# A change to a kernel

A Trainium2 kernel in Tile. Each change is traced through the code before it is run; then its result is given, and at the end why.

## The reference

~~~python
import math
import jax, jax.numpy as jnp
from jax import lax
import numpy as np
D_MODEL = 1024
BATCH = 1
SEQ = 1024
DEPTH = 1
EPS = 1e-6
Q_BLOCK = 128
H_A = 8
QK_NOPE = 128
QK_ROPE = 64
V_DIM = 128
Q_LORA = 256
KV_LORA = 128
ROPE_THETA = 10000.0
H_B = 16
KV_B = 4
GROUP = H_B // KV_B
HD_B = 64
WINDOW = 128
NUM_BUCKETS = 32
MAX_DISTANCE = 128
D_FF = 2816
CONV_W = 3
W_IN_SIZES = (Q_LORA, KV_LORA + QK_ROPE, H_B * HD_B, KV_B * HD_B, KV_B * HD_B, D_MODEL, D_MODEL)
W_IN_COLS = sum(W_IN_SIZES)
W_IN_SPLITS = tuple(int(s) for s in np.cumsum(W_IN_SIZES)[:-1])
kernel_name = "hybrid_mla_swa_gated_convffn_encoder"
def rms_norm(x, g):
    xf = x.astype(jnp.float32)
    y = xf * lax.rsqrt(jnp.mean(xf * xf, axis=-1, keepdims=True) + EPS)
    return (y * g.astype(jnp.float32)).astype(x.dtype)
def apply_rope(x, positions):
    half = QK_ROPE // 2
    inv_freq = ROPE_THETA ** (-jnp.arange(half, dtype=jnp.float32) / half)
    ang = positions.astype(jnp.float32)[:, None] * inv_freq[None, :]
    cos = jnp.cos(ang)[None, :, None, :]
    sin = jnp.sin(ang)[None, :, None, :]
    xf = x.astype(jnp.float32)
    x1, x2 = xf[..., :half], xf[..., half:]
    out = jnp.concatenate([x1 * cos - x2 * sin, x2 * cos + x1 * sin], axis=-1)
    return out.astype(x.dtype)
def t5_bucket(rel):
    nb = NUM_BUCKETS // 2
    max_exact = nb // 2
    base = (rel > 0).astype(jnp.int32) * nb
    n = jnp.abs(rel)
    nf = jnp.maximum(n, 1).astype(jnp.float32)
    large = max_exact + (jnp.log(nf / max_exact) / math.log(MAX_DISTANCE / max_exact)
                         * (nb - max_exact)).astype(jnp.int32)
    large = jnp.minimum(large, nb - 1)
    return base + jnp.where(n < max_exact, n, large)
def mla_branch(q_lat, kv_lat, positions, q_a_norm_g, w_q_b, kv_a_norm_g, w_kv_b):
    B, S, _ = q_lat.shape
    q = (rms_norm(q_lat, q_a_norm_g) @ w_q_b).reshape(B, S, H_A, QK_NOPE + QK_ROPE)
    q = jnp.concatenate([q[..., :QK_NOPE], apply_rope(q[..., QK_NOPE:], positions)], axis=-1)
    c_kv, k_rope = kv_lat[..., :KV_LORA], kv_lat[..., KV_LORA:]
    kv = (rms_norm(c_kv, kv_a_norm_g) @ w_kv_b).reshape(B, S, H_A, QK_NOPE + V_DIM)
    k_nope, v = kv[..., :QK_NOPE], kv[..., QK_NOPE:]
    k_rope = apply_rope(k_rope[:, :, None, :], positions)
    k = jnp.concatenate([k_nope, jnp.broadcast_to(k_rope, (B, S, H_A, QK_ROPE))], axis=-1)
    scale = 1.0 / math.sqrt(QK_NOPE + QK_ROPE)
    nblk = S // Q_BLOCK
    qb = q.reshape(B, nblk, Q_BLOCK, H_A, QK_NOPE + QK_ROPE).transpose(1, 0, 2, 3, 4)
    def attend(q_blk):
        s = jnp.einsum('bqhd,bkhd->bhqk', q_blk, k, preferred_element_type=jnp.float32) * scale
        p = jax.nn.softmax(s, axis=-1).astype(v.dtype)
        return jnp.einsum('bhqk,bkhd->bqhd', p, v)
    o = lax.map(attend, qb)
    return o.transpose(1, 0, 2, 3, 4).reshape(B, S, H_A * V_DIM)
def window_branch(q, k, v, rel_bias, sinks):
    B, S, _ = q.shape
    q = q.reshape(B, S, KV_B, GROUP, HD_B)
    k = k.reshape(B, S, KV_B, HD_B)
    v = v.reshape(B, S, KV_B, HD_B)
    pad = ((0, 0), (WINDOW, WINDOW), (0, 0), (0, 0))
    kp = jnp.pad(k, pad)
    vp = jnp.pad(v, pad)
    span = Q_BLOCK + 2 * WINDOW
    a = jnp.arange(Q_BLOCK, dtype=jnp.int32)[:, None]
    c = jnp.arange(span, dtype=jnp.int32)[None, :]
    rel = c - WINDOW - a
    in_band = jnp.abs(rel) <= WINDOW
    bias = rel_bias[t5_bucket(rel)].astype(jnp.float32)
    bias = bias.transpose(2, 0, 1).reshape(KV_B, GROUP, Q_BLOCK, span)
    sink = sinks.astype(jnp.float32).reshape(1, KV_B, GROUP, 1, 1)
    scale = 1.0 / math.sqrt(HD_B)
    nblk = S // Q_BLOCK
    qb = q.reshape(B, nblk, Q_BLOCK, KV_B, GROUP, HD_B).transpose(1, 0, 2, 3, 4, 5)
    def attend(args):
        q_blk, n = args
        start = n * Q_BLOCK
        k_blk = lax.dynamic_slice_in_dim(kp, start, span, axis=1)
        v_blk = lax.dynamic_slice_in_dim(vp, start, span, axis=1)
        key_pos = start - WINDOW + c
        valid = in_band & (key_pos >= 0) & (key_pos < S)
        s = jnp.einsum('bqhgd,bkhd->bhgqk', q_blk, k_blk,
                       preferred_element_type=jnp.float32) * scale + bias
        s = jnp.where(valid, s, -1e30)
        sink_col = jnp.broadcast_to(sink, (B, KV_B, GROUP, Q_BLOCK, 1))
        p = jax.nn.softmax(jnp.concatenate([s, sink_col], axis=-1), axis=-1)[..., :span]
        return jnp.einsum('bhgqk,bkhd->bqhgd', p.astype(v_blk.dtype), v_blk)
    o = lax.map(attend, (qb, jnp.arange(nblk, dtype=jnp.int32)))
    return o.transpose(1, 0, 2, 3, 4, 5).reshape(B, S, H_B * HD_B)
def conv_ffn(h, w_up, conv_w, conv_b, w_down):
    u = h @ w_up
    up = jnp.pad(u, ((0, 0), (1, 1), (0, 0)))
    u = up[:, :-2] * conv_w[0] + up[:, 1:-1] * conv_w[1] + up[:, 2:] * conv_w[2] + conv_b
    g, val = u[..., :D_FF], u[..., D_FF:]
    return (jax.nn.silu(g) * val) @ w_down
def setup_inputs(seed: int = 0) -> dict:
    key = jax.random.key(seed)
    ks = jax.random.split(key, 20)
    f32 = jnp.float32
    L = DEPTH
    def nrm(k, shape, scale):
        return jax.random.normal(k, shape, f32) * scale
    def gain(k, shape):
        return 1.0 + 0.05 * jax.random.normal(k, shape, f32)
    return {
        "x": jax.random.normal(ks[0], (BATCH, SEQ, D_MODEL), f32),
        "positions": jnp.arange(SEQ, dtype=jnp.int32),
        "norm1_g": gain(ks[1], (L, D_MODEL)),
        "w_in": nrm(ks[2], (L, D_MODEL, W_IN_COLS), D_MODEL ** -0.5),
        "q_a_norm_g": gain(ks[3], (L, Q_LORA)),
        "w_q_b": nrm(ks[4], (L, Q_LORA, H_A * (QK_NOPE + QK_ROPE)), Q_LORA ** -0.5),
        "kv_a_norm_g": gain(ks[5], (L, KV_LORA)),
        "w_kv_b": nrm(ks[6], (L, KV_LORA, H_A * (QK_NOPE + V_DIM)), KV_LORA ** -0.5),
        "rel_bias": nrm(ks[7], (NUM_BUCKETS, H_B), 0.5),
        "sinks": nrm(ks[8], (L, H_B), 0.5),
        "w_out": nrm(ks[9], (L, D_MODEL, D_MODEL), D_MODEL ** -0.5),
        "norm2_g": gain(ks[10], (L, D_MODEL)),
        "w_up": nrm(ks[11], (L, D_MODEL, 2 * D_FF), D_MODEL ** -0.5),
        "conv_w": nrm(ks[12], (L, CONV_W, 2 * D_FF), CONV_W ** -0.5),
        "conv_b": nrm(ks[13], (L, 2 * D_FF), 0.02),
        "w_down": nrm(ks[14], (L, D_FF, D_MODEL), D_FF ** -0.5),
        "final_norm_g": gain(ks[15], (D_MODEL,)),
    }
def reference(x, positions, norm1_g, w_in, q_a_norm_g, w_q_b, kv_a_norm_g, w_kv_b, rel_bias,
              sinks, w_out, norm2_g, w_up, conv_w, conv_b, w_down, final_norm_g):
    for l in range(DEPTH):
        h = rms_norm(x, norm1_g[l])
        proj = h @ w_in[l]
        q_lat, kv_lat, q_b, k_b, v_b, gate_a, gate_b = jnp.split(proj, W_IN_SPLITS, axis=-1)
        o_a = mla_branch(q_lat, kv_lat, positions, q_a_norm_g[l], w_q_b[l],
                         kv_a_norm_g[l], w_kv_b[l])
        o_b = window_branch(q_b, k_b, v_b, rel_bias, sinks[l])
        mixed = jax.nn.sigmoid(gate_a) * o_a + jax.nn.sigmoid(gate_b) * o_b
        x = x + mixed @ w_out[l]
        x = x + conv_ffn(rms_norm(x, norm2_g[l]), w_up[l], conv_w[l], conv_b[l], w_down[l])
    return rms_norm(x, final_norm_g)
_drawn_inputs = setup_inputs
def setup_inputs(seed=0):
    import zlib
    import numpy as np
    out = dict(_drawn_inputs(seed))
    spreads = {}
    factors = {'norm1_g': 6.766,
     'q_a_norm_g': 8.0,
     'kv_a_norm_g': 8.0,
     'sinks': 8.0,
     'conv_b': 22.712,
     'norm2_g': 8.0}
    for name, (base, spread) in spreads.items():
        noise = np.random.default_rng([zlib.crc32(name.encode()), seed]).standard_normal(out[name].shape)
        drawn = base * np.exp(spread * noise) if base else spread * noise
        out[name] = __import__('jax').numpy.asarray(drawn.astype(out[name].dtype))
    for name, factor in factors.items():
        out[name] = (out[name] * factor).astype(out[name].dtype)
    return out
~~~

## The kernel

This version passes the check below. Parts that the changes do not touch are left out, as marked.

~~~python
import math
from contextlib import ExitStack
import numpy as np
import concourse.bass as bass
import concourse.tile as tile
from concourse import mybir
from concourse._compat import with_exitstack
from concourse.masks import make_identity
F32 = mybir.dt.float32
BF16 = mybir.dt.bfloat16
F32R = mybir.dt.float32r
I32 = mybir.dt.int32
# ... lines 13 to 15 left out
PSUM = bass.MemoryType.PSUM
P = 128
S = 1024
D = 1024
NT = S // P
KD = D // P
EPS = 1e-6
H_A = 8
NOPE = 128
# ... lines 25 to 32 left out
D_FF = 2816
NF = D_FF // P
SPAN = P + 2 * WINDOW
LAT = Q_LORA + KV_LORA + ROPE
# ... lines 37 to 40 left out
C_GB = C_GA + D
# ... lines 42 to 49 left out
MAGIC = 12582912.0
PI_IN = 3.1415925
def f32(ap):
    return ap.bitcast(F32)
@with_exitstack
def encoder_layer(ctx, tc, x, positions, norm1_g, w_in, q_a_norm_g, w_q_b, kv_a_norm_g, w_kv_b,
                  rel_bias, sinks, w_out, norm2_g, w_up, conv_w, conv_b, w_down, final_norm_g,
                  onehot, freq, out):
    nc = tc.nc
    x, w_in, w_q_b, w_kv_b = x[0], w_in[0], w_q_b[0], w_kv_b[0]
    w_out, w_up, conv_w, w_down, out = w_out[0], w_up[0], conv_w[0], w_down[0], out[0]
    cp = ctx.enter_context(tc.tile_pool(name="cp", bufs=1))
    wp = ctx.enter_context(tc.tile_pool(name="wp", bufs=1))
# ... lines 63 to 69 stand in the diff
    qr_d = [dp.tile([P, H_A, 512], F32, name=f"qr_d{j}") for j in range(2)]
    lat_d = dp.tile([NT, P, Q_LORA + KV_LORA], F32, name="lat_d")
    wqk_d = dp.tile([2, P, H_A, P], F32, name="wqk_d")
    wq_v = w_q_b.rearrange("(k p) (h c) -> p k h c", p=P, c=NOPE + ROPE)
    kv_w = w_kv_b.rearrange("p (h c) -> p h c", c=NOPE + VD)
    def weights(src, a, b, pool=None):
        raw = wp.tile([P, a, b], F32, tag="raw", bufs=2, name="raw")
        nc.sync.dma_start(raw, src)
        n = 4 if pool is None else 1
        hi = (pool or wp).tile([P, a, b], F32R, tag="whi", bufs=n, name="whi")
        lo = (pool or wp).tile([P, a, b], F32R, tag="wlo", bufs=n, name="wlo")
        nc.scalar.copy(hi, raw)
        nc.gpsimd.tensor_tensor(lo, raw, f32(hi), op=ALU.subtract)
        return hi, lo
    def weights4(src, a, b, c):
        raw = wp.tile([P, a, b, c], F32, tag="raw", bufs=2, name="raw")
        for i in range(a):
            nc.sync.dma_start(raw[:, i], src[:, i])
        hi = wp.tile([P, a, b, c], F32R, tag="whi", bufs=4, name="whi")
        lo = wp.tile([P, a, b, c], F32R, tag="wlo", bufs=4, name="wlo")
        nc.scalar.copy(hi, raw)
        nc.gpsimd.tensor_tensor(lo, raw, f32(hi), op=ALU.subtract)
        return hi, lo
    def columns(w, c0, n, pool=None):
        k = w.shape[0] // P
        return weights(w[:, c0:c0 + n].rearrange("(k p) c -> p k c", p=P), k, n, pool)
    def split(hi, lo, src):
        nc.scalar.copy(hi, src)
        nc.vector.tensor_tensor(lo, src, f32(hi), op=ALU.subtract)
    def three(ps, terms):
        n = len(terms)
        for i, (a, b) in enumerate(terms):
            nc.tensor.matmul(ps, a, b, start=(i == 0), stop=(i == n - 1))
# ... lines 103 to 114 left out
    def row(pool, src, n, name):
        t = pool.tile([P, n], F32, name=name)
        nc.sync.dma_start(t, bass.AP(src.tensor, src.offset, [[0, P], [1, n]]))
# ... lines 118 to 120 left out
    cosv = cp.tile([P, NT, hr], F32, name="cosv")
    sinv = cp.tile([P, NT, hr], F32, name="sinv")
    kr = cp.tile([P, NT, ROPE], F32, name="kr")
    c_kr = Q_LORA + KV_LORA
    def rope(dst, src, cs, sn, t1, t2):
        for lo_, sign in ((0, -1.0), (hr, 1.0)):
            a, b = src[..., lo_:lo_ + hr], src[..., hr - lo_:ROPE - lo_]
            nc.vector.tensor_tensor(t1[..., lo_:lo_ + hr], a, cs, op=ALU.mult)
            nc.vector.scalar_tensor_tensor(t2[..., lo_:lo_ + hr], b, sign, sn, op0=ALU.mult, op1=ALU.mult)
        nc.vector.tensor_tensor(dst, t1, t2, op=ALU.add)
# ... lines 131 to 135 left out
    for j in range(2):
        ht_h.append(big([P, KD, 512], f"ht_h{j}"))
        ht_l.append(big([P, KD, 512], f"ht_l{j}"))
    with ExitStack() as p0:
        rp = p0.enter_context(tc.tile_pool(name="rp", bufs=1))
        ps = p0.enter_context(tc.tile_pool(name="ps0", bufs=1, space=PSUM))
        xts = []
        n1row = rp.tile([P, D], F32, name="n1row")
        wl = []
        def load_x(i):
            xts.append(rp.tile([P, D], F32, tag="xt", bufs=4, name="xt"))
            nc.sync.dma_start(xts[i], x[i * P:(i + 1) * P, :])
        def load_wl(j):
            raw = rp.tile([P, 2, LAT], F32, tag="wraw", bufs=4, padded_shape=[P, 2, 512], name="wlraw")
            nc.sync.dma_start(raw, w_in[2 * P * j:2 * P * (j + 1), :LAT].rearrange("(k p) c -> p k c", p=P))
            hi = rp.tile([P, 2, LAT], F32R, name=f"wlhi{j}")
            lo = rp.tile([P, 2, LAT], F32R, name=f"wllo{j}")
            nc.vector.tensor_copy(hi, raw)
            eng = nc.vector if j % 2 else nc.gpsimd
            eng.tensor_tensor(lo, raw, f32(hi), op=ALU.subtract)
            wl.append((hi, lo))
        warm = ps.tile([P, 512], F32, tag="pj", bufs=4, name="warm")
        for _ in range(WARM):
# ... lines 159 to 161 left out
        load_x(0)
        nc.sync.dma_start(n1row, bass.AP(norm1_g.tensor, norm1_g.offset, [[0, P], [1, D]]))
        load_wl(0)
        load_wl(1)
        load_x(1)
        load_wl(2)
        load_wl(3)
        for i in range(2, 4):
            load_x(i)
        def normed(i):
            if i == len(xts):
                load_x(i)
            xt = xts[i]
            tok = slice(i * P, (i + 1) * P)
# ... lines 176 to 180 left out
            pt = ps.tile([P, KD, P], F32, tag="pt", bufs=2, name="pt")
            for k in range(KD):
                nc.tensor.transpose(pt[:, k, :], xt[:, k * P:(k + 1) * P], ident)
            hf, tok = i // 4, slice(i % 4 * P, (i % 4 + 1) * P)
# ... lines 185 to 208 left out
        def absorb_load():
            for src in (wq_v[:, 0, :, :NOPE], wq_v[:, 1, :, :NOPE], kv_w[:, :, :NOPE]):
                raw = rp.tile([P, H_A, NOPE], F32, tag="wraw", bufs=4, name="wqn")
# ... lines 212 to 227 left out
        for i in range(NT):
# ... lines 229 to 239 left out
            tok = slice(i % 4 * P, (i % 4 + 1) * P)
            pj = ps.tile([P, 512], F32, tag="pj", bufs=4, name="pj")
            terms = []
            for k in range(KD):
                wh, wlo = wl[k // 2][0][:, k % 2, :], wl[k // 2][1][:, k % 2, :]
# ... lines 245 to 285 left out
    with ExitStack() as pa:
        ap_ = pa.enter_context(tc.tile_pool(name="ap_", bufs=1, reuse_waits="tile"))
        ps = pa.enter_context(tc.tile_pool(name="psA", bufs=1, space=PSUM, reuse_waits="tile"))
        def project(w, hf, post):
            hi, lo = w()
            pj = ps.tile([P, 512], F32, tag="pj", bufs=3, name="pj")
            tok = slice(hf * 512, (hf + 1) * 512)
# ... lines 293 to 337 left out
        def gates(t, name, c0):
            w = once(c0 + t * P)
            def post(pj, tok):
                hf = tok.start // 512
# ... lines 342 to 351 left out
        def values():
            wv = [columns(w_in[4 * P * j:4 * P * (j + 1)], C_V, KV_B * HD_B) for j in range(2)]
            for i in range(NT):
                tok = slice(i % 4 * P, (i % 4 + 1) * P)
                pj = ps.tile([P, 512], F32, tag="pj", bufs=3, name="pv")
                pv = pj[:, :KV_B * HD_B]
                terms = []
                for k in range(KD):
                    wh, wlo = wv[k // 4][0][:, k % 4, :], wv[k // 4][1][:, k % 4, :]
# ... lines 361 to 365 left out
        def rotated():
            wr = weights4(wq_v[:, :, :, NOPE:], 2, H_A, ROPE)
            def turn(*srcs):
                pt = ps.tile([P, 512], F32, tag="sc", bufs=2, name="ptq")
# ... lines 370 to 389 left out
            def prep(i):
                tok = slice(i * P, (i + 1) * P)
# ... lines 392 to 403 left out
            for i in range(NT):
# ... lines 405 to 408 left out
                terms = []
# ... lines 410 to 443 left out
        def s1(t, n):
# ... lines 445 to 459 left out
            for j in range(2):
                sc = ps.tile([P, 512], F32, tag="sc", bufs=2, name="sc")
                three(sc[:, :w], [(qss[t][j][:, q0], kws[g][0][:, kc]), (qss[t][j][:, q0], kws[g][1][:, kc])])
                nc.vector.tensor_tensor_reduce(
                    out=st[:, j, SPAN - w:SPAN], in0=sc[:, :w], in1=bt[:, j, c0:c0 + w], scale=-1.0,
                    scalar=nsink[:, 2 * t + j:2 * t + j + 1], op0=ALU.add, op1=ALU.min,
# ... lines 466 to 472 left out
        def s2(t, n):
            st = sts.pop((t, n))
            _, nk = around(n)
            w = nk * P
            pt = ps.tile([P, 4, 2, P], F32, tag="pt", bufs=1, name="ptw")
            for c in range(nk):
                for j in range(2):
                    c0 = SPAN - w + c * P
                    nc.tensor.transpose(pt[:, c, j, :], st[:, j, c0:c0 + P], ident)
            pth = ap_.tile([P, 3, 2, P], F32R, tag="pth", bufs=2, name="pth")
            ptl = ap_.tile([P, 3, 2, P], F32R, tag="ptl", bufs=2, name="ptl")
            split(pth[:, :nk], ptl[:, :nk], pt[:, :nk])
            pts_[t, n] = pth, ptl
        def s3(t, n):
            pth, ptl = pts_.pop((t, n))
            lo_k, nk = around(n)
            g = t // 2
            hf, nn = n // 4, n % 4
            if nn == 0:
                obs[t, hf] = ap_.tile([P, 512], F32, tag="ob", bufs=3, name="ob")
            ob = obs[t, hf]
            q0 = slice(nn * P, (nn + 1) * P)
            po = ps.tile([P, 512], F32, tag="po", bufs=1, name="po")
            terms = []
            for c in range(nk):
                v = vw[:, lo_k + c, g, :]
                terms += [(v, pth[:, c]), (v, ptl[:, c])]
            pov = po[:, :2 * P].rearrange("p (j q) -> p j q", q=P)
            three(pov, terms)
            t2 = ap_.tile([HD_B, 2, P], F32, tag="t2", bufs=2, name="t2")
            nc.scalar.copy(t2, pov[HD_B:])
            for j in range(2):
                nc.vector.tensor_tensor(ob[j * HD_B:(j + 1) * HD_B, q0], pov[:HD_B, j], t2[:, j], op=ALU.add)
            if n == NT - 1:
                for hf in range(2):
                    ob = obs.pop((t, hf))
                    nc.vector.tensor_tensor(ob, ob, gts.pop((t, "b", hf)), op=ALU.mult)
                    nc.sync.dma_start(mb_d[t][:, hf * 512:(hf + 1) * 512], ob)
        def drain(gen):
            for _ in gen:
                pass
        rot = rotated()
        next(rot)
        for _ in values():
            next(rot, None)
# ... lines 518 to 524 left out
        def steps():
            for t in range(KD):
                gb, ga = gates(t, "b", C_GB), gates(t, "a", C_GA)
                if t < KD - 1:
                    q_ = queries(t + 1)
                    gens = [gb[0], gb[1], ga[0], q_[0], ga[1], q_[1]]
                    total = 24
                    if t % 4 == 3:
                        gens += keys((t + 1) // 2)
                        total = 32
                else:
                    gens = [gb[0], ga[0], gb[1], ga[1], dense_start()]
                    total = 20
                chain_ = (None for gen in gens for _ in gen)
                done, pos = 0, 0
                for n in range(NT):
                    for stage in range(3):
                        if stage == 0:
                            if n + 1 < NT:
                                s1(t, n + 1)
                            elif t + 1 < KD:
# ... lines 546 to 550 left out
                        elif t > 0:
                            s3(t - 1, NT - 1)
                        pos += 1
                        while done < math.ceil(total * pos / 24):
                            next(chain_, None)
                            done += 1
                    if n == NT - 1:
                        drain(chain_)
                    yield t, n
        todo = steps()
        with tc.manual_schedule(engines={mybir.EngineType.PE}):
            while next(todo) != (KD - 1, MANUAL):
                pass
        drain(todo)
# ... lines 565 to 573 stand in the diff
        lt_h, lt_l = lt["h"], lt["l"]
        scale = 1.0 / math.sqrt(NOPE + ROPE)
        wqk = {}
        qs = {}
        def absorbing(u):
            h = u % H_A
            return weights4(wqk_d.rearrange("k p h c -> p k h c")[:, :, h:h + 4, :], 2, 4, P)
        wqk[0] = absorbing(0)
        def absorbed(u, tag="pj"):
            h, hf = u % H_A, u // H_A
            qh, ql = qs[u] = [bp.tile([P, 512], F32R, tag="q", bufs=4, name="q") for _ in range(2)]
            tok = slice(hf * 512, (hf + 1) * 512)
            if tag == "pj":
                pj = ps.tile([P, 512], F32, tag="pj", bufs=1, name="pjq")
            else:
                pj = ps.tile([P, S], F32, tag="sc", bufs=2, name="pjs")[:, :512]
            terms = []
            for k in range(2):
                wh, wlo = [w[:, k, h % 4] for w in wqk[u // 4]]
                terms += [(wh, lt_h[:, k, tok]), (wh, lt_l[:, k, tok]), (wlo, lt_h[:, k, tok])]
            three(pj, terms)
            split(qh, ql, pj)
        pes = {}
        def scores(i):
# ... lines 598 to 600 left out
            q0 = slice(qt * P, (qt + 1) * P)
            sc = ps.tile([P, S], F32, tag="sc", bufs=2, name="sc")
            for kf in range(2):
                kc = slice(kf * 512, (kf + 1) * 512)
                three(sc[:, kc], [(qh[:, q0], lt_h[:, 2, kc]), (qh[:, q0], lt_l[:, 2, kc]), (ql[:, q0], lt_h[:, 2, kc]),
                                  (qr[:, h, q0], lt_h[:, 3, kc]), (qr[:, h, q0], lt_l[:, 3, kc])])
            nm = cp.tile([P, 1], F32, tag="nmb", bufs=4, name="nmb")
            nc.vector.tensor_reduce(nm, sc, axis=AX.X, op=ALU.max, negate=True)
# ... lines 609 to 611 left out
            pe = pes[i] = bp.tile([P, S], F32, tag="p", bufs=3, name="p")
            nc.scalar.activation(pe, sc, AF.Exp, bias=nms, scale=scale, accum_out=sm)
            ri = cp.tile([P, 1], F32, tag="rib", bufs=4, name="rib")
            nc.vector.reciprocal(ri, sm)
            nc.gpsimd.tensor_tensor(pe, pe, ri.broadcast_to([P, S]), op=ALU.mult)
        pT = {}
        def turned(i):
            u, qt = i // 4, i % 4
            pe = pes.pop(i)
            if qt == 0:
                pT[u] = [[bp.tile([P, 4, 512], F32R, tag="pT", bufs=4, name="pT") for _ in range(2)] for _ in range(2)]
            qq = slice(qt * P, (qt + 1) * P)
            for gk in range(2):
                pt = ps.tile([P, 4, P], F32, tag="pt", bufs=2, name="pt")
                for c in range(4):
                    kcol = (gk * 4 + c) * P
                    nc.tensor.transpose(pt[:, c, :], pe[:, kcol:kcol + P], ident)
                split(pT[u][0][gk][:, :, qq], pT[u][1][gk][:, :, qq], pt)
        ocs = {}
        def weighted(u):
            th, tl = pT.pop(u)
            po = ps.tile([P, 512], F32, tag="po", bufs=1, name="po")
            terms = []
            for gk in range(2):
                for c in range(4):
                    vh, vl = ct[0][:, gk * 4 + c, :], ct[1][:, gk * 4 + c, :]
                    terms += [(vh, th[gk][:, c, :]), (vh, tl[gk][:, c, :]), (vl, th[gk][:, c, :])]
            three(po, terms)
            oh_, ol_ = [bp.tile([P, 512], F32R, tag="oc", bufs=2, name="oc") for _ in range(2)]
            split(oh_, ol_, po)
            ocs[u] = oh_, ol_
        def mixed(u):
            h, hf = u % H_A, u // H_A
            tok = slice(hf * 512, (hf + 1) * 512)
            oh_, ol_ = ocs.pop(u)
            pj = ps.tile([P, 512], F32, tag="pj", bufs=1, name="pjo")
            wh, wlo = wv[0][:, h, :], wv[1][:, h, :]
            three(pj, [(wh, oh_), (wh, ol_), (wlo, oh_)])
            gat = bp.tile([P, 512], F32, tag="gat", bufs=1, name="gat")
            nc.sync.dma_start(gat, ga_d[h][:, tok])
# ... lines 652 to 662 stand in the diff
        cv = craw.rearrange("p (t c) -> p t c", c=KV_LORA)
        nc.sync.dma_start(cv, lat_d.rearrange("t p c -> p t c")[:, :, Q_LORA:])
        ct = [bp.tile([P, NT, KV_LORA], F32R, name=f"ct{j}") for j in range(2)]
        split(ct[0], ct[1], cv)
        wvr = wp.tile([P, H_A, VD], F32, tag="raw", bufs=2, name="wvr")
        nc.sync.dma_start(wvr, kv_w[:, :, NOPE:])
        wv = [bp.tile([P, H_A, VD], F32R, name=f"wv{j}") for j in range(2)]
        nc.scalar.copy(wv[0], wvr)
        nc.gpsimd.tensor_tensor(wv[1], wvr, f32(wv[0]), op=ALU.subtract)
        scores(1)
        ni = H_A * NT
        for i in range(ni):
            u, qt = i // 4, i % 4
            if i + 2 < ni:
                scores(i + 2)
            if qt == 0 and u > 0:
                weighted(u - 1)
            turned(i)
            if qt == 0 and u + 1 < ni // 4:
                absorbed(u + 1)
            if qt == 1 and u > 0:
# ... lines 684 to 703 stand in the diff
        ps = pc.enter_context(tc.tile_pool(name="psC", bufs=1, space=PSUM, reuse_waits="tile"))
        n2row = xp.tile([P, D], F32, name="n2row")
        cwr = cc.tile([2 * NF, 4, P], F32, name="cwr")
        for j in range(4):
            src = conv_w[j] if j < 3 else conv_b[0]
            nc.sync.dma_start(cwr[:, j], src.rearrange("(f p) -> f p", p=P))
        turns = {}
        def second(i, xt):
            hn = cc.tile([P, D], F32, tag="hn", bufs=2, name="hn")
            ss = cp.tile([P, 1], F32, tag="ss", bufs=4, name="ss2")
            nc.scalar.activation(hn, xt, AF.Square, accum_out=ss)
            r = rstd_of(cp, ss, D)
            nc.vector.scalar_tensor_tensor(hn, xt, r, n2row, op0=ALU.mult, op1=ALU.mult)
            pt = ps.tile([P, KD, P], F32, tag="pt", bufs=3, name="pt")
            for k in range(KD):
                nc.tensor.transpose(pt[:, k], hn[:, k * P:(k + 1) * P], ident)
            turns[i] = pt
            q = slice(i % 4 * P, (i % 4 + 1) * P)
            def put(c, src, eng):
                hi, lo = hs[c][:, 0, :, q], hs[c][:, 1, :, q]
                nc.scalar.copy(hi, src)
                sub(eng, lo, src, f32(hi))
            def part():
                return cc.tile([P, 4, P], F32, tag="tt", bufs=3, name="tt")
# ... lines 728 to 736 stand in the diff
            sub(nc.vector, t1, c12, b11)
            put(T1, t1, nc.gpsimd)
# ... lines 739 to 800 stand in the diff
                    nc.tensor.transpose(pt[:, j * 2 * NF:(j + 1) * 2 * NF], cwr[:, j], ident[:2 * NF, :2 * NF])
                nc.vector.tensor_copy(cw, pt[:, :8 * NF].rearrange("p (j f) -> p j f", f=2 * NF))
        second(*waiting)
    c1.close()
    ring = [0]
    def operand(shape, src, eng):
        pair = ring[0] % 2
        ring[0] += 1
        t = wp.tile([P, 2] + shape, F32R, tag=("whi", "wlo")[pair], bufs=4, name="op")
        nc.scalar.copy(t[:, 0], src)
        sub(eng, t[:, 1], src, f32(t[:, 0]))
        return t
    pairs = [(2 * j, 2 * j + 1) for j in range(NF // 2)]
# ... lines 814 to 816 left out
    def raw_down(pair):
        got = []
        for f in pair:
            if f == 0:
                a = wp.tile([P, S], F32, tag="raw", bufs=2, name="ra")
                w = wp.tile([P, D], F32, tag="raw", bufs=2, name="rw")
            elif f == 1:
                a = wp.tile([P, S], F32, tag="whi", bufs=4, name="ra")
                w = wp.tile([P, D], F32, tag="wlo", bufs=4, name="rw")
            else:
                a = dpool["de"].tile([P, S], F32, tag="ra", bufs=6, name="ra")
                w = dpool["de"].tile([P, D], F32, tag="rw", bufs=6, name="rw")
            nc.sync.dma_start(a, act_d[f])
# ... lines 830 to 833 left out
    def operand2(src, eng):
# ... lines 835 to 837 left out
        tag = ("whi", "wlo", "op2", "op2")[n]
        pool = wp if n < 2 else dpool["de"]
        t = pool.tile([P, 2, 512], F32R, tag=tag, bufs=4 if n < 2 else 10, name="op2")
        nc.scalar.copy(t[:, 0], src)
        sub(eng, t[:, 1], src, f32(t[:, 0]))
        return t
    def preps2(group):
# ... lines 845 to 849 left out
        for phase in range(7):
            got = []
            for pair in group:
# ... lines 853 to 856 left out
                b11, b12, b21, b22 = w0[:, :512], w0[:, 512:], w1[:, :512], w1[:, 512:]
                pt_ = parts
                if phase == 0:
                    got.append((operand2(a11, G), operand2(b11, V)))
                elif phase == 1:
                    got.append((operand2(a12, G), operand2(b21, V)))
                elif phase == 2:
                    add(G, part(pair, "s1"), a21, a22)
                    sub(G, part(pair, "t1"), b12, b11)
                    sub(G, part(pair, "s2"), pt_[pair, "s1"], a11)
                    sub(V, part(pair, "t2"), b22, pt_[pair, "t1"])
                    got.append((operand2(pt_[pair, "s2"], G), operand2(pt_[pair, "t2"], V)))
                elif phase == 3:
                    got.append((operand2(pt_[pair, "s1"], G), operand2(pt_[pair, "t1"], V)))
                elif phase == 4:
                    sub(G, part(pair, "s4"), a12, pt_[pair, "s2"])
                    got.append((operand2(pt_[pair, "s4"], G), operand2(b22, V)))
                elif phase == 5:
                    sub(G, part(pair, "s3"), a11, a21)
                    sub(V, part(pair, "t3"), b22, b12)
                    got.append((operand2(pt_[pair, "s3"], G), operand2(pt_[pair, "t3"], V)))
                else:
                    sub(G, part(pair, "t4"), b21, pt_[pair, "t2"])
                    got.append((operand2(a22, G), operand2(pt_[pair, "t4"], V)))
            yield got
    with ExitStack() as pd:
        dd = pd.enter_context(tc.tile_pool(name="dd", bufs=1, reuse_waits="tile"))
        ps = pd.enter_context(tc.tile_pool(name="psD", bufs=1, space=PSUM, reuse_waits="tile"))
        def raw_up(f, odd):
            pool, tag = ((wp, "raw"), (dd, "raw2"))[odd]
            t = pool.tile([P, KD, P], F32, tag=tag, bufs=2, name="wu")
            nc.sync.dma_start(t, w_up[:, f * P:(f + 1) * P].rearrange("(k p) c -> p k c", p=P))
            return t
        def preps(f):
            wg, wv_ = raw_up(f, f % 2), raw_up(NF + f, f % 2)
            a11, a12, a21, a22 = wg[:, :4], wg[:, 4:], wv_[:, :4], wv_[:, 4:]
            def part():
                return dd.tile([P, 4, P], F32, tag="s", bufs=4, name="s")
            yield operand([4, P], a11, nc.gpsimd)
            yield operand([4, P], a12, nc.gpsimd)
            s1_, s2_ = part(), part()
            add(nc.gpsimd, s1_, a21, a22)
            sub(nc.gpsimd, s2_, s1_, a11)
            yield operand([4, P], s2_, nc.gpsimd)
            yield operand([4, P], s1_, nc.gpsimd)
            s3_ = part()
            sub(nc.gpsimd, s3_, a11, a21)
            yield operand([4, P], s3_, nc.gpsimd)
            s4_ = part()
            sub(nc.gpsimd, s4_, a12, s2_)
# ... lines 907 to 913 stand in the diff
            nc.vector.scalar_tensor_tensor(t[:, :S - 1], c[:, 1:], cw[:, 2, f:f + 1], t[:, :S - 1],
                                           op0=ALU.mult, op1=ALU.add)
            return t
        def kept(bank):
            t = dd.tile([P, 512], F32, tag="k", bufs=4, name="k")
            nc.scalar.copy(t, bank)
            return t
        def product(bank, a, c, start):
            n = 0
            for k in range(4):
                for i, j in ((0, 0), (0, 1), (1, 0)):
                    nc.tensor.matmul(bank, a[:, i, k], hs[c][:, j, k], start=(start and n == 0), stop=(n == 11),
# ... lines 926 to 932 stand in the diff
        def operand_next():
            p = next(todo, None)
            if p is not None:
                ready.append(p)
            elif len(ready2) < 2:
                if not raws:
                    raw_down(pairs[0])
                else:
# ... lines 941 to 947 stand in the diff
            product(bx, operand_next(), B11, True)
# ... lines 949 to 954 stand in the diff
            p5 = kept(bz)
            product(bx, operand_next(), T3, False)
            add(nc.vector, cv[:, T1h], bx, p5)
            product(bz, operand_next(), B22, False)
            add(nc.vector, cg[:, T1h], bz, u2)
            tg = conv(cg, f)
            nc.scalar.activation(tg, tg, AF.Silu)
            product(bx, operand_next(), T4, False)
# ... lines 963 to 969 stand in the diff
        ps = pe_.enter_context(tc.tile_pool(name="psE", bufs=1, space=PSUM, reuse_waits="tile"))
        dpool["de"] = de
        x2 = [de.tile([P, D], F32, name=f"x2_{i}") for i in range(NT)]
# ... lines 973 to 978 stand in the diff
            ss = cp.tile([P, 1], F32, tag="ss", bufs=4, name="ss3")
            nc.scalar.activation(y, x2[i], AF.Square, accum_out=ss)
            r = rstd_of(cp, ss, D)
            if i < 4:
                nc.scalar.mul(y, x2[i], r)
                nc.gpsimd.tensor_tensor(y, y, fgrow, op=ALU.mult)
            else:
                nc.vector.scalar_tensor_tensor(y, x2[i], r, fgrow, op0=ALU.mult, op1=ALU.mult)
            nc.sync.dma_start(out[i * P:(i + 1) * P, :], y)
        for gi, group in enumerate(groups):
            last = gi == len(groups) - 1
            if gi + 1 < len(groups):
# ... lines 991 to 993 left out
            for phase, (bank, up_, outs) in enumerate((
                    ("x", True, (0, 0)), ("y", True, (0, 0)), ("x", False, (0, 1)), ("y", True, (1, 1)),
                    ("y", False, (0, 1)), ("x", False, (1, 1)), ("x", False, (1, 0)))):
                opers = ready2.pop(0)
                p = next(todo2, None)
                if p is not None:
                    ready2.append(p)
                for tp in range(4):
                    if up_:
                        banks[bank, tp] = ps.tile([P, 512], F32, tag=bank, bufs=4, name="b" + bank)
                    b_ = banks[bank, tp]
                    tok = slice(tp * P, (tp + 1) * P)
                    terms = []
                    for a, w in opers:
                        terms += [(a[:, 0, tok], w[:, 0]), (a[:, 0, tok], w[:, 1]), (a[:, 1, tok], w[:, 0])]
                    for j, (l_, r_) in enumerate(terms):
                        nc.tensor.matmul(b_, l_, r_, start=(up_ and j == 0), stop=(j == len(terms) - 1),
                                         skip_group_check=not up_)
                    i = outs[0] * 4 + tp
                    cols = slice(outs[1] * 512, (outs[1] + 1) * 512)
                    add(nc.vector, x2[i][:, cols], b_, x2[i][:, cols])
# ... lines 1015 to 1031 left out
_INS = ["x", "positions", "norm1_g", "w_in", "q_a_norm_g", "w_q_b", "kv_a_norm_g", "w_kv_b", "rel_bias", "sinks",
        "w_out", "norm2_g", "w_up", "conv_w", "conv_b", "w_down", "final_norm_g"]
_OUTS = [((1, S, D), "float32")]
def kernel(**inputs):
# ... lines 1036 to 1042 left out
    for name, a in given.items():
        arrays[f"in_{name}_dram"] = a
        args.append(nc.dram_tensor(f"in_{name}_dram", a.shape, mybir.dt.from_np(a.dtype), kind="ExternalInput").ap())
    for i, (shape, dtype) in enumerate(_OUTS):
        dt = mybir.dt.from_np(np.dtype(dtype))
        args.append(nc.dram_tensor(f"out_{i}_dram", shape, dt, kind="ExternalOutput").ap())
# ... lines 1049 to 1053 left out
~~~

## The check

Each version is built for the chip and then run in the instruction-level simulator with its race detector on. The run must end, and the outputs must be finite and agree with the reference within bounds. A version can fail by a data race, a semaphore race, a deadlock, NaN or inf, wrong values, a read of memory that it has not written, or a refusal by the build. The simulator fills memory that was never written with NaN and refuses most reads of bytes that still belong to an earlier tile. Tile gives a tile its slot at its first write; tiles of one tag take their slots in the order in which the code first writes them, while other ready work may be reordered; a deadlock over slots is found when the kernel is built.

## Change 1, to the kernel above

~~~diff
--- before.py
+++ after.py
@@ -63,7 +63,7 @@
     dp = ctx.enter_context(tc.tile_pool(name="dp", bufs=1, space=bass.MemoryType.DRAM))
     ga_d = [dp.tile([P, S], F32, name=f"ga_d{t}") for t in range(KD)]
     mb_d = [dp.tile([P, S], F32, name=f"mb_d{t}") for t in range(KD)]
-    mx_d = [dp.tile([2, KD, P, 512], F32, name=f"mx_d{j}") for j in range(2)]
+    mx_d = [dp.tile([P, 4, 2, KD, P], F32, name=f"mx_d{j}") for j in range(2)]
     tc_d = dp.tile([H_B, TW], F32, name="tc_d")
     tb_d = {}
     lt_d = [dp.tile([P, 4, S], F32, name=f"lt_d{j}") for j in range(2)]
@@ -565,9 +565,33 @@
         s3(KD - 1, NT - 1)
     c1 = ExitStack()
     cc1 = c1.enter_context(tc.tile_pool(name="cc1", bufs=1, reuse_waits="tile"))
-    def mixed_part():
-        return cc1.tile([P, KD, P], F32R, tag="mh", bufs=4, name="mh")
-    mparts = [mixed_part() for _ in range(4)]
+    def sub(eng, dst, a, b):
+        eng.tensor_tensor(dst, a, b, op=ALU.subtract)
+    def add(eng, dst, a, b):
+        eng.tensor_tensor(dst, a, b, op=ALU.add)
+    x2_d = [[dp.tile([P, 512], F32, name=f"x2_d{i}_{cf}") for cf in range(2)] for i in range(NT)]
+    tiles = [(0, i) for i in range(NT)] + [(1, i) for i in (6, 7, 2, 3, 0, 1, 4, 5)]
+    wos = {0: [], 1: []}
+    mparts = {}
+    def load_mixed(n):
+        cf, i = tiles[n]
+        if cf == 1 and n < NT + 2:
+            return
+        t = mparts[i] = cc1.tile([P, 2, KD, P], F32R, tag="mh", bufs=2, name="mh")
+        for j in range(2):
+            nc.sync.dma_start(f32(t[:, j]), mx_d[i // 4][:, i % 4, j])
+    def out_product(n, py, xt):
+        cf, i = tiles[n]
+        cols = slice(cf * 512, (cf + 1) * 512)
+        m = mparts[i]
+        terms = []
+        for j, (wh, wlo) in wos[cf]:
+            for k in range(2):
+                mh, ml = m[:, 0, 2 * j + k], m[:, 1, 2 * j + k]
+                terms += [(mh, wh[:, k]), (mh, wlo[:, k]), (ml, wh[:, k])]
+        three(py, terms)
+        add(nc.vector, xt, py, xt)
+        nc.sync.dma_start(x2_d[i][cf], xt)
     with ExitStack() as pb:
         bp = pb.enter_context(tc.tile_pool(name="bp", bufs=1, reuse_waits="tile"))
         ps = pb.enter_context(tc.tile_pool(name="psB", bufs=1, space=PSUM, reuse_waits="tile"))
@@ -652,11 +676,14 @@
             mbt = bp.tile([P, 512], F32, tag="mbt", bufs=1, name="mbt")
             nc.sync.dma_start(mbt, mb_d[h][:, tok])
             nc.vector.tensor_tensor(gat, pj, gat, op=ALU.mult)
-            nc.gpsimd.tensor_tensor(mbt, mbt, gat, op=ALU.add)
+            (nc.vector if u == ni // 4 - 1 else nc.gpsimd).tensor_tensor(mbt, mbt, gat, op=ALU.add)
             mix = bp.tile([P, 2, 512], F32R, tag="mix", bufs=1, name="mix")
             nc.scalar.copy(mix[:, 0], mbt)
-            nc.gpsimd.tensor_tensor(mix[:, 1], mbt, f32(mix[:, 0]), op=ALU.subtract)
-            nc.gpsimd.dma_start(mx_d[hf].rearrange("j h p t -> h p j t")[h], f32(mix))
+            (nc.vector if u == ni // 4 - 1 else nc.gpsimd).tensor_tensor(mix[:, 1], mbt, f32(mix[:, 0]), op=ALU.subtract)
+            dst = mx_d[hf][:, :, :, h].rearrange("p i j t -> p j i t")
+            src = f32(mix).rearrange("p j (i t) -> p j i t", t=P)
+            for j in range(2):
+                (nc.sync if u == ni // 4 - 1 else nc.gpsimd).dma_start(dst[:, j], src[:, j])
         absorbed(0, "sc")
         scores(0)
         craw = bp.tile([P, S], F32, tag="p", bufs=3, name="craw")
@@ -684,20 +711,27 @@
                 mixed(u - 1)
             if qt == 2 and u % 4 == 1 and u + 3 < ni // 4:
                 wqk[(u + 3) // 4] = absorbing(u + 3)
+            if i in (ni - 16, ni - 14, ni - 12, ni - 7):
+                j = len(wos[0])
+                wos[0].append((j, columns(w_out[2 * P * j:2 * P * (j + 1)], 0, 512)))
+            if i == ni - 12:
+                load_mixed(0)
+                load_mixed(1)
+            if i == ni - 3 or i == ni - 1:
+                n = int(i == ni - 1)
+                tok = slice(tiles[n][1] * P, (tiles[n][1] + 1) * P)
+                xt = bp.tile([P, 512], F32, tag="q", bufs=4, name="xt")
+                nc.sync.dma_start(xt, x[tok, :512])
+                out_product(n, ps.tile([P, S], F32, tag="sc", bufs=2, name="pyb")[:, :512], xt)
+                load_mixed(n + 2)
         u = ni // 4 - 1
         weighted(u)
         mixed(u)
     hq = c0.enter_context(tc.tile_pool(name="hq", bufs=1, side="right", reuse_waits="tile"))
     cw = cp.tile([P, 4, 2 * NF], F32, name="cw")
     hs = [big([P, 2, 4, 512], f"hs{j}") for j in range(4)]
-    wo_late = hq.tile([P, 2, 4, 512], F32R, tag="hs", bufs=3, name="wo_late")
     B11, B21, B22, T1, T2, T3, T4 = range(7)
-    x2_d = [[dp.tile([P, 512], F32, name=f"x2_d{i}_{cf}") for cf in range(2)] for i in range(NT)]
     act_d = [dp.tile([P, S], F32, name=f"act_d{f}") for f in range(NF)]
-    def sub(eng, dst, a, b):
-        eng.tensor_tensor(dst, a, b, op=ALU.subtract)
-    def add(eng, dst, a, b):
-        eng.tensor_tensor(dst, a, b, op=ALU.add)
     with ExitStack() as pc:
         xp = pc.enter_context(tc.tile_pool(name="xp", bufs=1, side="right", reuse_waits="tile"))
         cc = pc.enter_context(tc.tile_pool(name="cc", bufs=1, reuse_waits="tile"))
@@ -728,9 +762,12 @@
             if i < 4:
                 put(B11, pt[:, :4], nc.vector)
                 put(B21, pt[:, 4:], nc.vector)
+            else:
+                put(B22, pt[:, 4:], nc.vector)
+            if (i + 4) % NT not in turns:
                 return
-            p0 = turns.pop(i - 4)
-            b11, b21, b12, b22 = p0[:, :4], p0[:, 4:], pt[:, :4], pt[:, 4:]
+            p0, p1 = turns.pop(i % 4), turns.pop(i % 4 + 4)
+            b11, b21, b12, b22 = p0[:, :4], p0[:, 4:], p1[:, :4], p1[:, 4:]
             c12 = part()
             nc.scalar.copy(c12, b12)
             t1 = part()
@@ -739,62 +776,46 @@
             t3 = part()
             sub(nc.vector, t3, b22, c12)
             put(T3, t3, nc.gpsimd)
-            put(B22, b22, nc.vector)
             t2 = part()
             add(nc.vector, t2, t3, b11)
             put(T2, t2, nc.gpsimd)
             t4 = part()
             sub(nc.vector, t4, b21, t2)
             put(T4, t4, nc.gpsimd)
-        def out_weights(cf, j, dst=None):
-            w = w_out[2 * P * j:2 * P * (j + 1)]
-            if dst is None:
-                return columns(w, cf * 512, 512)
-            raw = wp.tile([P, 2, 512], F32, tag="raw", bufs=2, name="raw")
-            nc.sync.dma_start(raw, w[:, cf * 512:(cf + 1) * 512].rearrange("(k p) c -> p k c", p=P))
-            nc.scalar.copy(dst[0], raw)
-            sub(nc.vector, dst[1], raw, f32(dst[0]))
-            return dst
-        wos = {0: [(j, out_weights(0, j)) for j in (0, 1)]}
-        wos[0] += [(j, out_weights(0, j, (wo_late[:, 0, 2 * j - 4:2 * j - 2], wo_late[:, 1, 2 * j - 4:2 * j - 2])))
-                   for j in (2, 3)]
-        wos[1] = [(j, out_weights(1, j)) for j in (2, 3)]
+        wo_raw = hq.tile([P, 4, 2, 512], F32, tag="hs", bufs=3, name="wo_raw")
+        for j in range(4):
+            nc.sync.dma_start(wo_raw[:, j], w_out[2 * P * j:2 * P * (j + 1), 512:].rearrange("(k p) c -> p k c", p=P))
         waiting = None
-        tiles = [(0, i) for i in range(NT)] + [(1, i) for i in (0, 4, 1, 5, 2, 6, 3, 7)]
-        loaded = []
-        def load_tile(cf, i):
-            cols = slice(cf * 512, (cf + 1) * 512)
-            mh, ml = [mparts.pop(0) if mparts else mixed_part() for _ in range(2)]
-            for j, t in enumerate((mh, ml)):
-                nc.sync.dma_start(f32(t), mx_d[i // 4].rearrange("j k p t -> j p k t")[j][:, :, i % 4 * P:(i % 4 + 1) * P])
-            xt = xp.tile([P, D], F32, tag="xt", bufs=3, name="xt")
+        xts = {}
+        def load_x(n):
+            cf, i = tiles[n]
+            xt = xts[n] = xp.tile([P, D], F32, tag="xt", bufs=3, name="xt")
             if cf == 1:
                 nc.sync.dma_start(xt[:, :512], x2_d[i][0])
+            cols = slice(cf * 512, (cf + 1) * 512)
             nc.sync.dma_start(xt[:, cols], x[i * P:(i + 1) * P, cols])
-            loaded.append((mh, ml, xt))
-        load_tile(*tiles[0])
-        for n, (cf, i) in enumerate(tiles):
+        load_x(2)
+        for n in range(2, len(tiles)):
+            cf, i = tiles[n]
             if n + 1 < len(tiles):
-                load_tile(*tiles[n + 1])
-            cols = slice(cf * 512, (cf + 1) * 512)
+                load_x(n + 1)
+                if n > 2:
+                    load_mixed(n + 1)
             if n == NT:
-                wos[1] += [(j, out_weights(1, j)) for j in (0, 1)]
+                for j in range(4):
+                    hi = wp.tile([P, 2, 512], F32R, tag="whi", bufs=4, name="whi")
+                    lo = wp.tile([P, 2, 512], F32R, tag="wlo", bufs=4, name="wlo")
+                    nc.scalar.copy(hi, wo_raw[:, j])
+                    sub(nc.vector, lo, wo_raw[:, j], f32(hi))
+                    wos[1].append((j, (hi, lo)))
                 hs += [hq.tile([P, 2, 4, 512], F32R, tag="hs", bufs=3, name=f"hs{j}") for j in range(4, 7)]
-            mh, ml, xt = loaded.pop(0)
-            py = ps.tile([P, 512], F32, tag="py", bufs=2, name="py")
-            terms = []
-            for j, (wh, wlo) in wos[cf]:
-                for k in range(2):
-                    kk_ = 2 * j + k
-                    terms += [(mh[:, kk_], wh[:, k]), (mh[:, kk_], wlo[:, k]), (ml[:, kk_], wh[:, k])]
-            three(py, terms)
-            add(nc.vector, xt[:, cols], py, xt[:, cols])
-            nc.sync.dma_start(x2_d[i][cf], xt[:, cols])
+            xt = xts.pop(n)
+            out_product(n, ps.tile([P, 512], F32, tag="py", bufs=2, name="py"), xt[:, cf * 512:(cf + 1) * 512])
             if cf == 1:
                 if waiting is not None:
                     second(*waiting)
                 waiting = i, xt
-            if n == 1:
+            if n == 3:
                 nc.sync.dma_start(n2row, bass.AP(norm2_g.tensor, norm2_g.offset, [[0, P], [1, D]]))
                 pt = ps.tile([P, S], F32, tag="pt", bufs=3, name="ptc")
                 for j in range(4):
@@ -907,7 +928,10 @@
             yield operand([4, P], s4_, nc.gpsimd)
             yield operand([4, P], a22, nc.gpsimd)
         def conv(c, f):
-            t = dd.tile([P, S], F32, tag="t", bufs=3, name="t")
+            if f == NF - 1:
+                t = wp.tile([P, S], F32, tag="whi", bufs=4, name="t")
+            else:
+                t = dd.tile([P, S], F32, tag="t", bufs=3, name="t")
             nc.scalar.activation(t, c, AF.Identity, bias=cw[:, 3, f:f + 1], scale=cw[:, 1, f:f + 1])
             nc.vector.scalar_tensor_tensor(t[:, 1:], c[:, :S - 1], cw[:, 0, f:f + 1], t[:, 1:],
                                            op0=ALU.mult, op1=ALU.add)
@@ -926,7 +950,9 @@
                                      skip_group_check=not start)
                     n += 1
         LEAD = 4
-        todo = (p for f in range(NF) for p in preps(f))
+        gens = [preps(f) for f in range(NF)]
+        first = [0, 0, 1, 1] + [0] * 5 + [1] * 5
+        todo = (p for g in [(next(gens[f]) for f in first)] + gens[2:] for p in g)
         todo2 = (p for group in groups for p in preps2(group))
         ready2 = []
         ready = [next(todo) for _ in range(LEAD)]
@@ -941,7 +967,7 @@
                     ready2.append(next(todo2))
             return ready.pop(0)
         T0h, T1h = slice(0, 512), slice(512, S)
-        for f in range(NF):
+        def unit(f):
             bx, by, bz = [ps.tile([P, 512], F32, tag=t, bufs=2, name=t) for t in ("bx", "by", "bz")]
             cg = dd.tile([P, S], F32, tag="c", bufs=3, name="cg")
             cv = dd.tile([P, S], F32, tag="c", bufs=3, name="cv")
@@ -949,6 +975,7 @@
             p1 = kept(bx)
             product(by, operand_next(), B21, True)
             add(nc.vector, cg[:, T0h], by, p1)
+            yield
             product(bx, operand_next(), T2, False)
             u2 = kept(bx)
             product(bz, operand_next(), T1, True)
@@ -963,7 +990,18 @@
             nc.scalar.copy(cv[:, T0h], bx)
             tv = conv(cv, NF + f)
             nc.vector.tensor_tensor(tg, tg, tv, op=ALU.mult)
-            (nc.gpsimd if f == NF - 1 else nc.sync).dma_start(act_d[f], tg)
+            if f < NF - 1:
+                nc.sync.dma_start(act_d[f], tg)
+            else:
+                last_act.append(tg)
+            yield
+        last_act = []
+        units = [unit(f) for f in range(NF)]
+        for f in (0, 1, 0, 1):
+            next(units[f])
+        for f in range(2, NF):
+            next(units[f])
+            next(units[f])
     c0.close()
     with ExitStack() as pe_:
         de = pe_.enter_context(tc.tile_pool(name="de", bufs=1, reuse_waits="tile"))
@@ -973,6 +1011,7 @@
         for i in range(NT):
             for cf in range(2):
                 nc.sync.dma_start(x2[i][:, cf * 512:(cf + 1) * 512], x2_d[i][cf])
+        nc.sync.dma_start(act_d[NF - 1], last_act[0])
         fgrow = row(de, final_norm_g, D, "fgrow")
         def finish(i):
             y = de.tile([P, D], F32, tag="ra", bufs=6, name="y")
~~~

### Trace

1. Hunks in order.
- `mx_d` becomes `[P, 4, 2, KD, P]` (p, i, j, h, t).
- `sub`, `add`, `x2_d` and `tiles` move up. `load_mixed` (tag "mh", 2 x 8 KiB in place of 4 x 4 KiB) and `out_product` are new.
- `mixed` writes the new layout with two DMAs; its last call uses vector and sync.
- The attention loop loads `wos[0]` and runs two output tiles through tags "q" and "sc".
- `wo_late` gives way to `wo_raw` (tag "hs"). `second` pairs tiles in either order, and the tile order of the second half changes.
- The last `tg` goes to tag "whi". Units 0 and 1 interleave, `todo` is reordered, and the DMA of `act_d[21]` moves into the next phase.

2. Layout of `mx_d`. The write is `dst = mx_d[hf][:, :, :, h].rearrange("p i j t -> p j i t")`, so `dst[:, j]` is [128, 4, 128]. The source `p j (i t) -> p j i t` gives the same shape, with token = i*128 + t. The read `mx_d[i // 4][:, i % 4, j]` is [128, 8, 128] in (p, h, t), and `t[:, j]` matches. In `out_product`, index 2j+k is the head, and weight rows 256j + 128k + p are row 128h + p of `w_out`. The contraction agrees. Both queues move F32 to F32, so no cast is asked of the HWDGE path.

3. Is `mx_d[0]` complete when `load_mixed(0)` runs? ni = 64, so that call is at i = 52 (u = 13). `mixed(7)` is issued at i = 33. `mx_d` is a pool tile, so Tile tracks the read after the writes. Tiles 2 and 3, loaded at i = 61 and 63, also lie in `mx_d[0]`. `mx_d[1]` is first read by `load_mixed(4)`, after `mixed(15)`. Closed.

4. Slots of whi/wlo in attention, 4 each. `absorbing` makes wqk[0], then [1] at u = 1, [2] at u = 5, [3] at u = 9. `wos[0]` is made at i = 48, 50, 52, 57. At i = 48 wqk[0..2] are spent: their last reader is `absorbed(11)`, issued at i = 40. Three new pairs join wqk[3]. The fourth needs wqk[3], whose last use `absorbed(15)` comes at i = 56, one step before 57. Each tile is 4 KiB, as is a wqk tile. No cycle.

5. Tag "q": at i = 61 the newest owners are qs[14] and qs[15], two tiles each. qs[14] serves rows 56..59, and `scores(59)` was issued at i = 57. The two `xt` tiles take those two slots. Tag "sc": at i = 61 `scores(63)` has already been issued; the new tile takes the buffer of scores(62), released by its max and Exp. At i = 63 it takes that of scores(63). Neither waits for later code. The product writes one 512-column bank, and `start` is set on its first term.

6. Tag "mh", two slots: 0,1 then 2,3. In the later loop, n = 2 loads nothing because `if n > 2`; n = 3 loads tile 4 after tile 2 was multiplied. Middle trip n = 6 loads tile 7 over tile 5, spent at n = 5. At n = 7 and 8, `n < NT + 2` returns, so n = 8, 9 (tiles 6, 7) use the resident copies. At n = 9 `load_mixed(10)` takes tile 6's slot, spent at n = 8. At n = 14, `load_mixed(15)` takes the slot spent at n = 13. `mparts[i]` always names the newest valid tile.

7. x rows: `load_x(n+1)` has three slots for n-1, n and n+1. Tile n-2 was consumed by `second` during iteration n-1. For n = 8, `x2_d[6][0]` was written at n = 6, before `load_x(8)` at n = 7. For n = 12, `x2_d[0][0]` was written in the attention loop. Both halves of `xt` are defined before `second` reads all D columns.

8. `wo_raw` is 16 KiB in tag "hs" of three. hs[4..6] need three slots, the last after `wo_raw` is read. The four splits at n = 8 precede their first writes, in `second(2)`. The new whi/wlo tiles at n = 8 replace `wos[0]`, last used at n = 7. No slot waits on a later event.

9. `second` runs over 6, 7, 2, 3, 0, 1, 4, 5. After 6 and 7 two "pt" tiles live; 2 takes the third and pops 2 and 6; 3 reuses one and pops 3 and 7. The same happens for 0, 1, 4, 5. Peak 3 of 3 buffers. `ptc` at n = 3 is evacuated well before. Banks: 3 x 2 plus 2 "py" = 8. p0 is always the low tile and p1 the high one; `q` uses i % 4 for both. B22 is written once for each i >= 4, and b22 is the same `pt[:, 4:]`. Values agree.

10. Operand order. `preps` yields seven: a11, a12, s2, s1, s3, s4, a22. `unit` uses two before its first yield and five after. The call order 0,1,0,1 consumes 2, 2, 5, 5, exactly `[0, 0, 1, 1] + [0] * 5 + [1] * 5`. Raw tiles: unit 0 holds wp "raw" (2), unit 1 holds "raw2" (2), so interleaving needs no third slot. Tag "s" is first used for 0, then for 1.

11. Could the interleave starve PSUM or tag "c"? bx and by of units 0 and 1 fill both buffers each; bz is first written later, unit 0 then unit 1. Each group has its own bank, so the `first_mm` of one unit cannot clear another's bits, which the Trainium skill's PSUM page says happens within one bank and quadrant. Tag "c" (3) order is cg0, cg1, cv0, cv1; cv1 waits for cg0 or cv0, finished in unit 0's second half, already issued. Tag "k": p1 is spent by the add before the yield on the printed lines. No cycle.

12. The last `tg` in whi. There are 154 operands, and index 153 is generated by the third call of unit 21. Even indices use whi: 148, 150, 152. Call 4 runs `raw_down(pairs[0])`, with one whi tile for f = 1. Calls 5 and 6 each make a phase of `preps2`. The tag choice in `operand2` is partly left out; with one pair and alternating whi/wlo, each phase takes one whi. Then `tg` takes the slot of 152, whose product (B22) is issued before `conv(cg, f)`. Live: ra, two op2, `tg`. `conv(cv, NF + f)` has index 43, so it remains in dd.

13. Does the release of `tg` depend on later code? `nc.sync.dma_start(act_d[NF - 1], last_act[0])` follows only the x2 loads, which wait for space of earlier tiles and not for any group product. The next whi allocation is inside the group loop, after that DMA, so it can take the slot. The read of `act_d[21]` by `raw_down` of the last pair needs `dpool["de"]`, set just before, and is issued within the group loop after the write. The DRAM tile orders the two.

14. Legality and names: no gpsimd operand is in PSUM; the vector adds have one PSUM input. `load_x` and `xts` are rebound only after their earlier users end; `last_act` is defined before any unit runs. Pool sizes are level ("mh" 16 KiB both ways, `wo_raw` the size of `wo_late`).

15. No fault follows from the printed lines. The riskiest new access is the long-lived `tg` in "whi"; the early `act_d[NF - 1]` DMA ahead of the group loop closes it. The remaining doubt is the hidden tag choice in `operand2`. The forecast is a pass.

Verdict before the run: it passes the check (chance of passing: 86 in 100).

### Result

The version passed the check.

## Why change 1 passed

A near version produced NaN or inf:

~~~text
NonfiniteError: mx_d1_80 has 16384 nan elements, 12.5%
~~~

From that version to this one:

~~~diff
--- before.py
+++ after.py
@@ -571,5 +571,5 @@
         eng.tensor_tensor(dst, a, b, op=ALU.add)
     x2_d = [[dp.tile([P, 512], F32, name=f"x2_d{i}_{cf}") for cf in range(2)] for i in range(NT)]
-    tiles = [(0, i) for i in (1, 2, 3, 5, 6, 7, 0, 4)] + [(1, i) for i in (0, 4, 1, 5, 2, 3, 6, 7)]
+    tiles = [(0, i) for i in range(NT)] + [(1, i) for i in (6, 7, 2, 3, 0, 1, 4, 5)]
     wos = {0: [], 1: []}
     mparts = {}
@@ -763,7 +763,10 @@
                 put(B11, pt[:, :4], nc.vector)
                 put(B21, pt[:, 4:], nc.vector)
+            else:
+                put(B22, pt[:, 4:], nc.vector)
+            if (i + 4) % NT not in turns:
                 return
-            p0 = turns.pop(i - 4)
-            b11, b21, b12, b22 = p0[:, :4], p0[:, 4:], pt[:, :4], pt[:, 4:]
+            p0, p1 = turns.pop(i % 4), turns.pop(i % 4 + 4)
+            b11, b21, b12, b22 = p0[:, :4], p0[:, 4:], p1[:, :4], p1[:, 4:]
             c12 = part()
             nc.scalar.copy(c12, b12)
@@ -774,5 +777,4 @@
             sub(nc.vector, t3, b22, c12)
             put(T3, t3, nc.gpsimd)
-            put(B22, b22, nc.vector)
             t2 = part()
             add(nc.vector, t2, t3, b11)
~~~

The easiest break lay in when `load_mixed` reads `mx_d[1]`. Tile orders a read only behind writes already traced in the code, and the code decides this case. The last `mixed(u)`, with u = 15, writes head 7 of `mx_d[1]` after the attention loop. At i = 61 and i = 63, `load_mixed(n + 2)` loads entries 2 and 3 of `tiles`, still inside that loop. Here `[(0, i) for i in range(NT)]` makes them tiles 2 and 3, both in `mx_d[0]`, which `mixed(7)` completed at i = 33. Entry 4, the first in `mx_d[1]`, is loaded at n = 3 of the later loop.

The near version's `(1, 2, 3, 5, 6, 7, 0, 4)` makes entry 3 tile 5, so at i = 63 it reads `mx_d[1]` with heads 0 to 6 written and head 7 not. One `dma_start` for one j reads 128 x 8 x 128 = 131072 elements; one head is 16384, or 12.5%, as the message says. The message names the tensor; the DMA itself is the likely reader. The second half starts with 6 and 7 because those stay resident, and the new pairing in `second` lets a high tile come first. The near version on a chip: not run.

The trace in hindsight. Step 3 decided it: it placed the loads at i = 61 and 63 in `mx_d[0]` and the first read of `mx_d[1]` after `mixed(15)`. Recounting bears that out. Step 15 ranked the `tg` in "whi" as riskiest, while the near version shows the load order to be a live risk. Step 12 rested on left-out lines for the tag choice in `operand2`; the pass settles that doubt, since a deadlock over slots is found when the kernel is built. Its printed part recounts: 22 x 7 = 154 operands, and 148, 150 and 152 take whi.

To carry over. When loads of an intermediate DRAM tile move ahead of the loop's end, list for each early load which tile it reads and whether the last write of that tile stands earlier in the code, since Tile orders a read only behind writes already traced.
